# A change to a kernel

A Trainium2 kernel in raw Bass. Each change is traced through the code before it is run; then its result is given, and at the end why.

## The inputs

From the reference program:

~~~python
D_MODEL = 1024
BATCH = 1
SEQ = 256
DEPTH = 2
D_CONV_A = 512
CONV_A_WIDTH = 3
D_CONV_B = 512
CONV_B_WIDTH = 31
N_HEADS = 16
HEAD_DIM = 64
D_ATTN = N_HEADS * HEAD_DIM
BLOCK_Q = 128
N_GROUPS = 4
EXPERTS_PER_GROUP = 8
N_EXPERTS = N_GROUPS * EXPERTS_PER_GROUP
TOP_K = 2
D_EXPERT = 512
ROW_CHUNK = 256
LN_EPS = 1e-5
DEEPNORM_ALPHA = (2 * DEPTH) ** 0.25
DEEPNORM_BETA = (8 * DEPTH) ** -0.25
N_EVEN = (DEPTH + 1) // 2
N_ODD = DEPTH // 2
D_IN_EVEN = 3 * D_CONV_A + 2 * D_CONV_B
D_MIX_EVEN = D_CONV_A + D_CONV_B
RMS_EPS = 1e-6
ROPE_THETA = 500000.0
SSD_HEAD_DIM = 64
SSD_D_INNER = D_MODEL
SSD_HEADS = SSD_D_INNER // SSD_HEAD_DIM
SSD_GROUPS = 4
SSD_D_STATE = 128
SSD_CONV = 4
SSD_CHUNK = 256
SSD_CONV_DIM = SSD_D_INNER + 2 * SSD_GROUPS * SSD_D_STATE
DIL_PAIRS = ((128, 1), (512, 4), (2048, 16))
DIL_HEAD_DIM = 64
DIL_HEADS_PER_GROUP = 8
DIL_HEADS = DIL_HEADS_PER_GROUP * len(DIL_PAIRS)
DIL_QKV = DIL_HEADS * DIL_HEAD_DIM
MOBA_HEAD_DIM = 64
def setup_inputs(seed=0):
    out = dict(first_inputs(seed))
    for name, value in second_inputs(seed + 1).items():
        if name != "x":
            out[name + "_2"] = value
    return out
def setup_inputs(seed=0):
    import zlib
    import numpy as np
    out = dict(_drawn_inputs(seed))
    spreads = {}
    factors = {'even_conv_b_bias': 3.97,
     'even_norm_b_b': 7.411,
     'router_group_b': 8.0,
     'router_expert_b': 6.291,
     'even_conv_b_2': 6.188,
     'even_q_norm_2': 8.0,
     'even_k_norm_2': 8.0,
     'odd_norm_w_2': 5.751,
     'odd_q_norm_2': 8.0,
     'odd_k_norm_2': 8.0}
    for name, (base, spread) in spreads.items():
        noise = np.random.default_rng([zlib.crc32(name.encode()), seed]).standard_normal(out[name].shape)
        drawn = base * np.exp(spread * noise) if base else spread * noise
        out[name] = jnp.asarray(drawn.astype(out[name].dtype))
    for name, factor in factors.items():
        out[name] = (out[name] * factor).astype(out[name].dtype)
    return out
~~~

## The kernel

This version passes the check below. Parts that the changes do not touch are left out, as marked.

~~~python
from contextlib import ExitStack
import numpy as np
import concourse.bass as bass
from concourse import mybir
F32 = mybir.dt.float32
I32 = mybir.dt.int32
ALU = mybir.AluOpType
ACT = mybir.ActivationFunctionType
AX = mybir.AxisListType.X
P = 128
TOK = 256
D = 1024
KT = D // P
# ... lines 14 to 52 left out
TURNS = ["x0", "x1", "x2", "x3", "h4", "qk0", "qk1", "qk2", "h5", "qk3", "qk4"]
# ... lines 54 to 63 left out
SSD_TABLES = [
    ("upto", P), ("ssd_add", HEAD_COLS), ("att_add", 4 * HEAD_COLS), ("cos", 16), ("sin", 16),
    ("dt_w", KT * 16), ("conv2_w", 64), ("conv2_b", 16), ("norm4", 8), ("norm5", 8),
# ... lines 67 to 113 left out
def build(nc, a, out, first=0, last=5):
    on = range(first, last + 1)
    turns = [n for n in TURNS if int({"x": n[1:], "h": n[1:], "q": "4" if n in
             ("qk0", "qk1", "qk2") else "5"}[n[0]]) in on]
    turn = {n: k for k, n in enumerate(turns)}
# ... lines 119 to 143 left out
    with ctx:
# ... lines 145 to 147 left out
        def sem(name):
            if name not in sems:
                sems[name] = ctx.enter_context(nc.semaphore(name))
            return sems[name]
        ring = sb("ring", RING * SLOT_WORDS)
        con = sb("tables_sb", EARLY + SLOT_WORDS)
# ... lines 154 to 159 left out
        def bank(b):
            return ps[:, b, :]
        def C(name):
            return con[:, CONST[name][0]:CONST[name][1]]
# ... lines 164 to 173 left out
        xT = xT_w.rearrange("p (k t) -> p k t", k=KT)
# ... lines 175 to 211 left out
        moved_T = sem("moved_T")
# ... lines 213 to 488 left out
        def _(pool):
            step = Steps(pool, "pool_step")
            def rotate(grp, gains):
                mul = ALU.mult
                for w in range(2):
# ... lines 494 to 521 left out
                    pool.sem_inc(sem("at_qk"), 1)
# ... lines 523 to 534 left out
                        pool.wait_ge(sem("late_in"), 16 * ((first == CONV) + (first < STICK) + 1))
# ... lines 536 to 542 left out
        def _(pe):
            def transposes(name, src, ready=lambda t, kk: None, tiles=(0, 1), at=range(4)):
                for b in [2 * t + kk for t in tiles for kk in range(2)]:
                    t, kk = b // 2, b % 2
                    ready(t, kk)
                    for j in range(4):
                        k = 4 * kk + j
                        ins = pe.transpose(bank(at[b])[:, j * P:(j + 1) * P],
                                           src[:, t, k * P:(k + 1) * P], ident)
                    ins.then_inc(transposed, 1)
            def wait_T(name, n=4):
                pe.wait_ge(moved_T, 4 * turn[name] + n)
# ... lines 555 to 561 left out
            def channels(g, b0):
                arrive(pe, g)
                w = slot8[slot(g)]
                for m in range(4):
                    o = ps[:, b0 + m // 2, (m % 2) * TOK:(m % 2 + 1) * TOK]
                    for k in range(KT):
                        ins = pe.matmul(o, w[:, k, m * P:(m + 1) * P], xT[:, k, :],
                                        start=(k == 0), stop=(k == KT - 1))
                ins.then_inc(chunk_done, 1)
            def tokens(g, b0):
                arrive(pe, g)
                w = slot8[slot(g)]
                for t in range(2):
                    for k in range(KT):
                        ins = pe.matmul(bank(b0 + t), xT[:, k, t * P:(t + 1) * P], w[:, k, :],
# ... lines 577 to 582 left out
            def residual(t, n):
                pe.matmul(bank(2 * t + n), C("alpha"), x[:, t, n * 512:(n + 1) * 512],
                          start=True, stop=False, skip_group_check=True)
            def output_tile(g0, n_chunks, mixT, c, t, parts=(0, 1)):
# ... lines 587 to 589 left out
                for n in parts:
                    for k in range(4):
                        ins = pe.matmul(bank(2 * t + n), mixT[:, 4 * c + k, t * P:(t + 1) * P],
# ... lines 593 to 606 left out
            def conv_mixers():
                g = base[CONV]
                pe.wait_ge(sem("padded"), 1)
                for _ in range(4):
                    pe.matmul(ps[:, 7, 0:TOK], xT[:, 0, 0:P], xT[:, 0, :], start=True, stop=True,
# ... lines 612 to 616 left out
                for k0, k1 in PIECES:
                    if k0:
                        pe.wait_ge(sem("piece_in" if k1 < KT else "late_in"), 16)
                    for m in range(4):
                        for k in range(k0, k1):
                            ins = pe.matmul(ps[:, m, 0:TOK], w[:, k, m * P:(m + 1) * P],
                                            xT[:, k, :], start=(k == 0), stop=(k == KT - 1),
# ... lines 624 to 650 left out
            def moe_round(tag, rnd, chunk, arrived, peeled, place, closing=None):
# ... lines 652 to 670 left out
                def quad(i, chunk_at, opening=False, closing=None):
# ... lines 672 to 712 left out
                    def put_back(t, n):
                        return pe.matmul(bank(2 * t + n), back[:, t * P:(t + 1) * P],
# ... lines 715 to 785 left out
            def experts(stage, layer):
                no, name = layer_no(stage), f"x{stage}"
                rw = C("router_w").rearrange("p (l k n) -> p l k n", l=2, k=KT)
                def router(t):
                    for k in range(KT):
# ... lines 791 to 796 left out
                        ins = pe.matmul(ps[:, 6, t * 36:(t + 1) * 36],
                                        xT[:, k, t * P:(t + 1) * P], rw[:, layer, k, :],
# ... lines 799 to 856 left out
                with pe.If(n > SLOTS):
                    pe.sem_inc(sem(f"m{layer}_more_chunk"), 1)
# ... lines 859 to 868 left out
            def stick_breaking():
# ... lines 870 to 877 left out
                def quarter(c, q):
# ... lines 879 to 882 left out
                    if c < 5:
                        for k in range(KT):
                            ins = pe.matmul(ps[:, 6 + q // 2, (q % 2) * TOK:(q % 2 + 1) * TOK],
                                            w[:, k, q * P:(q + 1) * P], xT[:, k, :],
                                            start=(k == 0), stop=(k == KT - 1))
                    else:
                        t = q // 2
                        for k in range(4 * (q % 2), 4 * (q % 2) + 4):
                            ins = pe.matmul(bank(6 + t), xT[:, k, t * P:(t + 1) * P], w[:, k, :],
# ... lines 892 to 894 left out
                def out(t, k):
# ... lines 896 to 903 left out
                    for n in range(2):
                        ins = pe.matmul(bank(STICK_OUT[t] + n), sk_mixT[:, k, t * P:(t + 1) * P],
# ... lines 906 to 925 left out
                        pe.wait_ge(sem("late_in"), 16 * ((first == CONV) + 1))
# ... lines 927 to 963 left out
                for t in range(2):
                    for k in range(KT):
                        ins = pe.matmul(bank(4 + t), xT[:, k, t * P:(t + 1) * P], w[:, k, :],
# ... lines 967 to 1023 left out
            def half(kind, g, part, b, ks=range(KT)):
# ... lines 1025 to 1031 left out
                if kind == "gate":
# ... lines 1033 to 1035 left out
                    for m in ms:
                        for k in range(KT):
                            ins = pe.matmul(ps[:, b + part, (m % 2) * TOK:(m % 2 + 1) * TOK],
                                            w[:, k, m * P:(m + 1) * P], xT[:, k, :],
                                            start=(k == 0), stop=(k == KT - 1))
                else:
                    for k in ks:
                        ins = pe.matmul(bank(b + part), xT[:, k, part * P:(part + 1) * P],
# ... lines 1044 to 1046 left out
            def seven(g, n):
# ... lines 1048 to 1064 left out
                x1, x2 = xT[:, :, 0:P], xT[:, :, P:TOK]
# ... lines 1066 to 1175 left out
            def ssd_dilated():
# ... lines 1177 to 1181 left out
                transposes("h4", at_h, ready, (0,))
                transposes("h4", at_h, ready, (1,))
                wait_T("h4")
# ... lines 1185 to 1188 left out
                    pe.wait_ge(sem("late_in"), 16 * ((first == CONV) + (first < STICK) + 1))
                for t in range(2):
                    for k in range(KT):
                        ins = pe.matmul(ps[:, 0, t * 16:(t + 1) * 16], xT[:, k, t * P:(t + 1) * P],
# ... lines 1193 to 1210 left out
                def turn_x(u):
# ... lines 1212 to 1214 left out
                    for j in range(4):
                        ins = pe.transpose(bank(2 + u % 2)[:, j * P:(j + 1) * P],
# ... lines 1217 to 1279 left out
                        some(shares.pop(0))
                    if 2 <= n < SSD_HEADS // 2:
                        square_sums(n - 2)
                    if n >= 1:
                        y(n - 1)
                    if n in (0, 2, 4, SSD_HEADS // 2):
                        some(shares.pop(0))
                square_sums(SSD_HEADS // 2 - 2)
                square_sums(SSD_HEADS // 2 - 1)
                attention(0, [(kind, g + 9 + n) for n, kind in enumerate("qkv")], opening=True)
                attention(1, [(kind, g + 12 + n) for n, kind in enumerate("qkv")])
                def early(c):
                    pe.wait_ge(sem("at_proj"), projected[0])
                    pe.wait_ge(sem("ss_y"), 2)
                    output_tile(g + 16, 3, mixT12, c, 0)
                attention(2, [("gate", g + 15)], [lambda: early(0), lambda: early(1)])
                output_tile(g + 16, 3, mixT12, 0, 1)
                pe.wait_ge(sem("at_weighed"), 2)
                pe.wait_ge(sem("at_o_moved"), 6)
                pe.wait_ge(sem("at_pT_moved"), 24)
                weights_T(0, 4)
                weights_T(1, 6)
                output_tile(g + 16, 3, mixT12, 1, 1, parts=(0,))
                pe.wait_ge(sem("at_wT_used"), 1)
                weights_T(2, 4)
                output_tile(g + 16, 3, mixT12, 1, 1, parts=(1,))
                pe.wait_ge(sem("at_mixT"), 1)
                output(g + 16, 3, mixT12, 2)
            def block_attention():
                g = base[MOBA]
                def ready(t, kk):
                    pe.wait_ge(sem(f"h_ready{t}"), (2 if SSD in on else 0) + kk + 1)
                transposes("h5", at_h, ready, (0,))
# ... lines 1313 to 1319 stand in the diff
                for part in range(2):
                    half("gate", g + 3, part, 6)
                no = 1 if SSD in on else 0
                attention(g_no(3), [(kind, g + 4 + n) for n, kind in enumerate("qkv")],
                          opening=True)
                def first_weights():
                    pe.wait_ge(sem("at_weighed"), 2 * no + 1)
                    pe.wait_ge(sem("at_proj"), projected[0])
                    weights_T(0, 0)
                def gate(m):
                    if m == 0:
                        pe.wait_ge(sem("at_wT_used"), spreads[0])
                    half("gate", g + 7, m // 2, 0, range(2, KT) if m % 2 else range(0, 2))
                def early():
                    pe.wait_ge(sem("at_proj"), projected[0])
                    pe.wait_ge(sem("at_mixT"), no + 1)
                    output_tile(g + 8, 2, mixT12, 0, 0)
                attention(g_no(4), [], turned=first_weights,
                          fills=[lambda: gate(0), lambda: gate(1), lambda: gate(2),
                                 lambda: gate(3), early])
                output_tile(g + 8, 2, mixT12, 0, 1, parts=(0,))
                pe.wait_ge(sem("at_weighed"), 2 * no + 2)
                pe.wait_ge(sem("at_pT_moved"), 8 * (g_no(4) + 1))
                weights_T(1, 4)
                output_tile(g + 8, 2, mixT12, 0, 1, parts=(1,))
                pe.wait_ge(sem("at_mixT"), no + 2)
                output(g + 8, 2, mixT12, 1)
            if first != CONV:
                pe.wait_ge(const_in, 32)
            run = {CONV: conv_mixers, MOE0: lambda: experts(MOE0, 0), STICK: stick_breaking,
                   MOE1: lambda: experts(MOE1, 1), SSD: ssd_dilated, MOBA: block_attention}
            for stage in on:
                run[stage]()
        @block.scalar
        def _(act):
# ... lines 1355 to 1360 left out
            def move_T(name, dst, scale=1.0, banks=None, order=range(4), moved=moved_T,
                       at=range(4)):
                for b in banks or (0, 1):
                    act.wait_ge(transposed, 4 * turn[name] + order.index(b) + 1)
                    kk = b % 2
                    act.activation(dst[:, 4 * kk:4 * kk + 4, (b // 2) * P:(b // 2 + 1) * P],
                                   bank(at[b]).rearrange("p (k c) -> p k c", k=4), ACT.Copy,
                                   scale=scale).then_inc(moved, 1)
            def done(g):
                act.wait_ge(chunk_done, g + 1)
            def root(n, at=0):
# ... lines 1372 to 1374 left out
                step.run(act.activation(y, root_w[:, at:at + n], ACT.Ln, scale=-2.0))
                act.activation(y, y, ACT.Exp, scale=-0.5).then_inc(sem("norm_act"), 1)
            def two_banks(b):
                return ps[:, b:b + 2, :]
            def conv_mixers():
                g = base[CONV]
                move_T("x0", xT, banks=(0, 2))
                for c in range(2):
                    done(g + c)
                    src = bank(6).rearrange("p (m t) -> p m t", m=2) if c else ps[:, 0:2, 0:TOK]
# ... lines 1385 to 1390 left out
                for m in (2, 3):
                    act.activation(cv_g[:, m, :], cv_gpad[:, m, 0:TOK], ACT.Identity,
                                   bias=C("conv_bb")[:, m:m + 1], scale=taps[:, m, 0:1])\
                        .then_inc(sem("cv_act_out"), 1)
                done(g + 2)
                act.activation(cv_a.rearrange("p (b m) t -> p b (m t)", b=2), two_banks(4),
                               ACT.Copy).then_inc(sem("cv_act_out"), 1)
                taps = C("conv_a").rearrange("p (m k) -> p m k", m=4)
                act.wait_ge(sem("cv_stages"), 1)
                for m in range(4):
                    act.activation(cv_y[:, m, :], cv_apad[:, m, 0:TOK], ACT.Copy,
                                   scale=taps[:, m, 0:1]).then_inc(sem("cv_act_out"), 1)
# ... lines 1403 to 1406 left out
                for m in range(4):
                    act.activation(cv_mixT[:, 4 + m, :], cv_g[:, m, :], ACT.Silu,
                                   bias=C("norm_b")[:, m:m + 1], scale=C("norm_g")[:, m:m + 1])\
# ... lines 1410 to 1414 left out
            def moe_round(tag, rnd, chunk, first_chunk):
# ... lines 1416 to 1420 left out
                def move_xg(count, ks=slice(4, 8), words=slice(0, 512)):
                    act.wait_ge(s("gathered"), count)
                    act.activation(xg[:, ks, :],
                                   ps[:, 7, words].rearrange("p (k s) -> p k s", s=P),
                                   ACT.Copy).then_inc(s("xg_high"), 1)
# ... lines 1426 to 1429 left out
                def quad(i, closing=False):
                    def move_hidden(e):
                        act.wait_ge(s("turning"), i * QUAD + (n2 * QUAD + e + 1))
                        act.activation(hidT[:, e, :], ps[:, 4 + e % 2, 0:P],
                                       ACT.Copy).then_inc(s("hidden_turned"), 1)
# ... lines 1435 to 1441 left out
                    act.activation(back, ps[:, 4, 0:TOK], ACT.Copy).then_inc(s("back_moved"), 1)
# ... lines 1443 to 1445 left out
                    if closing:
                        act.wait_ge(sem("ln_rows"), 2 * rnd + 1)
                        act.activation(lnr[:, 0, :].rearrange("p (n c) -> p n c", n=2),
                                       two_banks(4), ACT.Copy).then_inc(sem("ln_gain_moved"), 1)
# ... lines 1450 to 1452 left out
                    act.activation(yg[:, 0:512], bank(6), ACT.Copy).then_inc(s("yg_moved"), 1)
# ... lines 1454 to 1457 left out
            def experts(stage, layer):
                move_T(f"x{stage}", xT, banks=(0, 1))
                if stage != first:
                    root(1, 1)
                move_T(f"x{stage}", xT, banks=(2,), moved=sem("router_fed"))
                act.wait_ge(sem("router_fed"), layer_no(stage))
                act.sem_inc(moved_T, 1)
# ... lines 1465 to 1480 left out
            def stick_breaking():
                g = base[STICK]
                if turned_raw:
                    for t in range(2):
                        roots[0] += 1
                        act.wait_ge(sem("norm_dve"), roots[0])
                        act.activation(x[:, t, 512:], bank(2 * t + 1), ACT.Identity,
                                       bias=shift[:, t, 0:1], scale=rstd[:, t, 0:1])\
                            .then_inc(sem("norm_act"), 1)
                    cols = C("ffn_cols")
                    for b in (0, 2):
                        act.wait_ge(transposed, 4 * turn["x2"] + b + 1)
                        for k in range(4):
                            ins = act.activation(
                                xT[:, k, (b // 2) * P:(b // 2 + 1) * P],
                                bank(b)[:, k * P:(k + 1) * P], ACT.Identity,
                                bias=cols[:, KT + k:KT + k + 1], scale=cols[:, k:k + 1])
                        ins.then_inc(moved_T, 1)
                else:
                    move_T("x2", xT)
                def take(c):
# ... lines 1502 to 1504 left out
                    if kind == 2:
                        ins = act.activation(sk_v[:, :, half * 512:(half + 1) * 512],
                                             two_banks(b), ACT.Copy)
                    else:
                        m = KT * kind + 4 * half
                        ins = act.activation(
                            sk_qk[:, m:m + 4].rearrange("p (b m) t -> p b (m t)", b=2),
                            two_banks(b), ACT.Copy, scale=1.0 if kind else 0.125)
                    ins.then_inc(sem("sk_taken"), 1)
                def log_part(pr):
                    act.wait_ge(sem("sk_az"), pr + 1)
                    step.run(act.activation(sk_l[:, pr % 2], sk_l[:, pr % 2], ACT.Exp,
                                            scale=-1.0))
# ... lines 1518 to 1523 left out
                for n in range(SB_PAIRS):
# ... lines 1525 to 1537 left out
                    act.activation(sk_mixT[:, n, :], ps[:, 3, c:c + TOK], ACT.Copy)\
# ... lines 1539 to 1546 left out
            def keep(g, n):
# ... lines 1548 to 1551 left out
                act.activation(kept[n], ps[:, b + (n == 1), 0:TOK], ACT.Copy)\
# ... lines 1553 to 1562 left out
            def head_root(grp, kind):
# ... lines 1564 to 1566 left out
                act.activation(head_y[:, w], head_y[:, w], ACT.Exp, scale=-0.5)\
                    .then_inc(sem("head_y"), 1)
            def attention(grp, out_g, ahead, between=lambda pr: None, late=False):
                if grp in (0, g_no(3)):
                    move_T(qk_turn(grp), at_qkT, gain_of(grp, 0), (0, 2), at=qk_banks(grp))
                else:
                    move_T(qk_turn(grp), at_qkT, gain_of(grp, 0), (2, 0), (2, 3, 0, 1), at=qk_banks(grp))
# ... lines 1574 to 1586 left out
                def move_pT(pr):
# ... lines 1588 to 1591 left out
                    act.activation(at_pT[:, 0, :], ps[:, 4, 0:HEAD_COLS], ACT.Copy)\
# ... lines 1593 to 1609 left out
                if grp != g_no(3):
                    keep(q, 1)
                exps(0)
                if grp == g_no(3):
                    keep(q, 1)
                keep(q, 2)
                move_pT(0)
                between(0)
                exps(1)
                move_pT(1)
                between(1)
                squared(grp + 1, "q")
                keep(k, 0)
                exps(2)
                keep(k, 1)
                head_root(grp + 1, "q")
                keep(k, 2)
                move_pT(2)
                exps(3)
                squared(grp + 1, "k")
                move_pT(3)
                keep(v, 0)
                head_root(grp + 1, "k")
                keep(v, 1)
                keep(v, 2)
            def spread(grp):
                act.activation(at_wx[grp % 2].rearrange("p t (h d) -> p (t h) d", d=64),
                               at_wt[:, grp].rearrange("p t h -> p (t h)").unsqueeze(2)
                               .broadcast_to([P, 16, 64]), ACT.Copy).then_inc(sem("at_wx"), 1)
            def rms(stage):
                for t in range(2):
                    wait_x(act, stage, (t,))
# ... lines 1642 to 1652 stand in the diff
                    act.activation(dt_v[3], dt_v[2], ACT.Ln, bias=ones[:, 0:1])\
                        .then_inc(sem("ss_soft"), 1)
                    act.activation(dt_v[4][:, 0, :], C("a_log"), ACT.Exp).then_inc(sem("ss_soft"), 1)
                w, b = C("conv2_w").rearrange("p (m k) -> p m k", k=4), C("conv2_b")
                for c in range(4):
                    if c == 2:
                        soft_dt()
                    done(g + c)
                    for m in range(4):
                        src = ps[:, 4 + 2 * (c % 2) + m // 2, (m % 2) * TOK:(m % 2 + 1) * TOK]
                        k = 4 * c + m
                        if c >= 2 and m == 0:
                            act.wait_ge(sem("ss_conv"), 4 * (c - 1))
                        act.activation(ss_pad[:, c % 2, m, 3:3 + TOK], src, ACT.Copy)\
                            .then_inc(sem("ss_taken"), 1)
                        act.activation(xa[:, k, :], src, ACT.Identity, bias=b[:, k:k + 1],
                                       scale=w[:, k, 3:4]).then_inc(sem("ss_taken"), 1)
                silu_table()
                for m in range(16):
                    act.wait_ge(sem("ss_conv"), m + 1)
                    act.activation(xa[:, m, :], xa[:, m, :], ACT.Silu).then_inc(sem("ss_silu"), 1)
                for c in range(2):
                    done(g + 4 + c)
                    act.activation(ss_z[:, 4 * c:4 * c + 4, :]
                                   .rearrange("p (b m) t -> p b (m t)", b=2), two_banks(4 + 2 * c),
                                   ACT.Silu).then_inc(sem("ss_z"), 1)
                roots_table()
                for q, b in enumerate(SSD_BANKS):
                    act.wait_ge(sem("ss_bc"), q + 1)
                    act.activation(ss_cb[:, q, :], ps[:, b, 0:HEAD_COLS], ACT.Copy)\
                        .then_inc(sem("ss_cb"), 1)
                def square(pr):
# ... lines 1685 to 1692 left out
                        act.activation(ss_arg[:, h % 2, :], ss_arg[:, h % 2, :], ACT.Exp)\
                            .then_inc(sem("ss_e"), 1)
                    c = g + 6 + n // 2
                    if n in (0, 2, 4):
                        keep(c, 0)
                        keep(c, 1)
                    if n in (2, 4):
                        squared(0, "qk"[(n - 2) // 2])
                    if n >= 1:
                        square(n - 1)
                    if n in (0, 2, 4):
                        keep(c, 2)
                    if n in (3, 5):
                        head_root(0, "qk"[(n - 3) // 2])
                square(SSD_HEADS // 2 - 1)
                def between(pr):
                    if pr == 0:
                        roots[0] += 1
                        act.wait_ge(sem("norm_dve"), roots[0])
                        step.run(act.activation(ss_root[1], ss_root[0], ACT.Ln, scale=-2.0))
                        act.activation(ss_root[1], ss_root[1], ACT.Exp, scale=-0.5)\
                            .then_inc(sem("norm_act"), 1)
                attention(0, 0, [(kind, g + 9 + n) for n, kind in enumerate("qkv")], between)
                attention(1, 1, [(kind, g + 12 + n) for n, kind in enumerate("qkv")])
                attention(2, 2, [("gate4", g + 15)])
                roots_table()
                act.wait_ge(sem("at_weighed"), 1)
                act.activation(at_em, at_em, ACT.Exp).then_inc(sem("at_em_exp"), 1)
                act.wait_ge(sem("at_weighed"), 2)
                spread(0)
                spread(1)
                act.wait_ge(sem("at_wT"), 1)
                spread(2)
# ... lines 1726 to 1731 stand in the diff
                squared(n, "q")
                keep(g + 1, 0)
                keep(g + 1, 1)
                head_root(n, "q")
                keep(g + 1, 2)
                squared(n, "k")
                keep(g + 2, 0)
                keep(g + 2, 1)
                head_root(n, "k")
                keep(g + 2, 2)
                take("gate5", g + 3, 6)
                roots_table()
                attention(n, 0, [(kind, g + 4 + c) for c, kind in enumerate("qkv")])
                no = 1 if SSD in on else 0
                act.wait_ge(sem("at_weighed"), 2 * no + 1)
                spread(0)
                attention(n + 1, 1, [("gate6", g + 7)], late=True)
                act.wait_ge(sem("at_weighed"), 2 * no + 2)
                spread(1)
            if first != CONV:
                act.wait_ge(const_in, 32)
            run = {CONV: conv_mixers, MOE0: lambda: experts(MOE0, 0), STICK: stick_breaking,
                   MOE1: lambda: experts(MOE1, 1), SSD: ssd_dilated, MOBA: block_attention}
            for stage in on:
                run[stage]()
        @block.vector
        def _(dve):
            step = Steps(dve, "dve_step")
            mul, add, sub, eq = ALU.mult, ALU.add, ALU.subtract, ALU.is_equal
            roots = [0]
            def two_banks(b):
                return ps[:, b:b + 2, :]
            def move_T(name, dst, banks=(2, 3), column=None, order=range(4), at=range(4),
                       gain=None):
                for b in banks:
                    kk = b % 2
                    dve.wait_ge(transposed, 4 * turn[name] + order.index(b) + 1)
                    o = dst[:, 4 * kk:4 * kk + 4, (b // 2) * P:(b // 2 + 1) * P]
                    i = bank(at[b]).rearrange("p (k c) -> p k c", k=4)
                    if gain is not None:
                        ins = dve.tensor_scalar(o, i, gain, 0.125, mul, mul)
                    elif column is None:
                        ins = dve.tensor_copy(o, i)
                    else:
                        f = column[:, 4 * kk:4 * kk + 4].unsqueeze(2).broadcast_to([P, 4, P])
                        ins = dve.tensor_tensor(o, i, f, mul)
                    ins.then_inc(moved_T, 1)
# ... lines 1779 to 1784 left out
            def root_begin(o, i, scale, eps, at=0):
                v, y, w = root_parts(o, at)
                dve.tensor_scalar(v, i, -0.5 * scale, -0.5 * eps, mul, add)\
# ... lines 1788 to 1800 left out
            def inv_root(o, i, scale, eps):
                root_end(o, root_begin(o, i, scale, eps))
# ... lines 1803 to 1807 left out
            def half_statistics(at, t, n):
                step.add(dve.bn_stats(stats[:, t, n, :], bank(at[t] + n)))
            def layer_norm(stage, before_last=lambda: None):
# ... lines 1811 to 1835 left out
                def scaled(t):
# ... lines 1837 to 1841 left out
                    for n in range(2):
                        part = x[:, t, n * 512:(n + 1) * 512]
                        bias = lnr[:, 1, n * 512:(n + 1) * 512] if mixer else bank(6 + n)
# ... lines 1845 to 1849 left out
                if stage == MOE0 and turned_raw:
                    arrived(1)
                    statistics(1)
                    for t in range(2):
# ... lines 1854 to 1857 left out
                        dve.tensor_scalar(x[:, t, 0:512], bank(2 * t), mv[:, t, 0:1],
# ... lines 1859 to 1887 left out
            def conv_mixers():
                g = base[CONV]
                dve.memset(xT[:, 0, :], 0.0).then_inc(sem("padded"), 1)
                step.add(dve.memset(cv_gpad[:, :, 0:CONV_B - 1], 0.0))
                step.add(dve.memset(cv_apad[:, :, 0:CONV_A - 1], 0.0))
                move_T("x0", xT, banks=(1, 3))
                sig = cv_sig.rearrange("p (m t) -> p m t", m=4)
                def gated(c):
                    dve.wait_ge(chunk_done, g + c + 1)
                    dve.wait_ge(sem("cv_act_out"), c + 1)
                    src = bank(7).rearrange("p (m t) -> p m t", m=2) if c else ps[:, 2:4, 0:TOK]
# ... lines 1899 to 1917 left out
                dve.sem_inc(sem("cv_stages"), 1)
# ... lines 1919 to 1942 left out
            def moe_round(tag, rnd, chunk, first_chunk, weigh=None):
# ... lines 1944 to 1961 left out
                def quad(i, closing=False):
# ... lines 1963 to 1984 left out
                    dve.tensor_copy(yg[:, 512:], bank(7)).then_inc(s("yg_moved"), 1)
# ... lines 1986 to 1989 left out
            def experts(stage, layer):
                no = layer_no(stage)
                dve.memset(rankm[:, :, 32:], 0.0).then_inc(sem("padded"), 1)
                move_T(f"x{stage}", xT, banks=(3,))
# ... lines 1994 to 2065 left out
                with dve.If(n > SLOTS):
# ... lines 2067 to 2079 left out
                    for t in range(2):
                        dve.bn_stats(stats[:, t, 0, :], bank(2 * t))\
# ... lines 2082 to 2087 left out
            def stick_breaking():
                g = base[STICK]
                if turned_raw:
                    cols = C("ffn_cols")
                    for b in (1, 3):
                        dve.wait_ge(transposed, 4 * turn["x2"] + b + 1)
                        for k in range(4, 8):
                            ins = dve.tensor_scalar(
                                xT[:, k, (b // 2) * P:(b // 2 + 1) * P],
                                bank(b)[:, (k - 4) * P:(k - 3) * P], cols[:, k:k + 1],
                                cols[:, KT + k:KT + k + 1], mul, add)
                        ins.then_inc(moved_T, 1)
# ... lines 2100 to 2108 left out
                else:
                    move_T("x2", xT)
# ... lines 2111 to 2144 left out
                    dve.wait_ge(sem("late_in"), 16 * ((first == CONV) + 1))
# ... lines 2146 to 2149 left out
                    if n + 1 < SB_PAIRS:
                        masked(n + 1)
                    logs(n)
                    if n + 1 < SB_PAIRS:
                        magnitude(n + 1)
                        soft(n + 1)
                    if n == 5:
                        add_residual(STICK, 1, STICK_OUT[1])
                    elif n == 6:
                        dve.wait_ge(chunk_done, g + 7)
                        add_residual(STICK, 0, STICK_OUT[0])
                layer_norm(STICK)
            rms_begun = {}
            def rms_begin(no, t):
                dve.wait_ge(sem("h_sq"), 2 * (no - 1) + t + 1)
                rms_begun[no, t] = root_begin(rms_r[:, t], mv[:, t, 0:1], 1.0 / D, RMS_EPS, 2 + t)
            def rms_norm(no, t):
                root_end(rms_r[:, t], rms_begun[no, t], 2 + t)
                for n in range(2):
                    c = slice(n * 512, (n + 1) * 512)
                    dve.tensor_scalar(at_h[:, t, c], x[:, t, c], rms_r[:, t, 0:1], None, mul)\
                        .then_inc(sem(f"h_ready{t}"), 1)
            def mean_squares(grp, kind):
                w = int(kind == "k")
                dve.wait_ge(sem("at_sq"), 2 * grp + w + 1)
                if grp:
                    dve.wait_ge(sem("at_qk"), 2 * (grp - 1) + w + 1)
                step.run(dve.tensor_reduce(head_w[:, w].rearrange("p t h -> p (t h)"),
                                           sq_words(grp).rearrange("p (h d) -> p h d", d=64),
                                           AX, add))
                dve.tensor_scalar(head_v[:, w], head_w[:, w], 1.0 / 64, RMS_EPS, mul, add)\
                    .then_inc(sem("head_v"), 1)
            def x_sums(name):
# ... lines 2183 to 2189 stand in the diff
                                                  (x1[:, low], x2[:, low], sub))):
                    if n in (1, 2):
                        dve.wait_ge(sem("added"), n0 + n)
                    dve.tensor_tensor(x_sum[n], a_, b_, op).then_inc(sem("added"), 1)
            summed = [0]
            def w_sums(upto):
                for n in range(summed[0], min(upto, 4 * len(sevens))):
                    summed[0] = n + 1
                    c, q = divmod(n, 4)
                    w = slot8[slot(sevens[c])]
                    if q == 0:
                        arrive(dve, sevens[c])
                    if n >= W_SUMS:
                        c6, q6 = divmod(n - W_SUMS, 4)
                        if q6 == 3:
                            dve.wait_ge(chunk_done, sevens[c6] + 1)
                        else:
                            dve.wait_ge(sem("product"), 6 * c6 + FREED_AT[q6])
                    if q in (1, 3):
                        dve.wait_ge(sem("w_sums"), n if q == 1 else n - 1)
                    w11, w12, w21, w22 = (w[:, 4 * a_:4 * a_ + 4, TOK * b_:TOK * b_ + TOK]
                                          for a_ in range(2) for b_ in range(2))
                    a_, b_ = ((w12, w11), (w22, w_sum[(n - 1) % W_SUMS]), (w22, w12),
                              (w21, w_sum[(n - 2) % W_SUMS]))[q]
                    dve.tensor_tensor(w_sum[n % W_SUMS], a_, b_, sub).then_inc(sem("w_sums"), 1)
            def corner(g):
                c, b = seven_no[g], seven_bank(g)
                o11, o22, cross, kind, grp = seven_out(g)
                dve.wait_ge(sem("product"), 6 * c + 5)
                dve.wait_ge(sem("kept"), 3 * c + 2)
                dve.tensor_tensor(kept[1], kept[1], ps[:, b + 1, TOK:], add)\
                    .then_inc(sem("added"), 1)
                if kind == 2 and grp:
# ... lines 2223 to 2230 left out
            def crossed(g):
# ... lines 2232 to 2234 left out
                dve.tensor_tensor(seven_out(g)[2], kept[2].unsqueeze(1).broadcast_to([P, 2, TOK]),
                                  bank(b + 1).rearrange("p (n c) -> p n c", n=2), add)\
                    .then_inc(sem("at_proj"), 1)
            def attention(grp, out_g, mask, g_ahead=None, between=lambda pr: None,
                          last=lambda: None, turned=lambda: None):
                if grp in (0, g_no(3)):
                    move_T(qk_turn(grp), at_qkT, (1, 3), at=qk_banks(grp), gain=gain_of(grp, 1))
                else:
                    move_T(qk_turn(grp), at_qkT, (3, 1), order=(2, 3, 0, 1), at=qk_banks(grp),
# ... lines 2244 to 2267 left out
                def move_o(b):
                    dve.wait_ge(sem("at_mixed"), 4 * grp + 2 * b + 2)
                    dve.tensor_copy(at_oT[:, out_g, 2 * b:2 * b + 2, :],
                                    bank(6 + b).rearrange("p (k t) -> p k t", k=2))\
# ... lines 2272 to 2299 left out
                move_pT(0)
                masked(1)
                corner(q)
                w_ahead(10)
                front(q)
                crossed(q)
                move_pT(1)
                between(1)
                masked(2)
                w_ahead(13)
                mean_squares(grp + 1, "q")
                move_pT(2)
                between(2)
                masked(3)
                w_ahead(16)
                corner(k)
                front(k)
                crossed(k)
                move_o(0)
                mean_squares(grp + 1, "k")
                move_pT(3)
                between(3)
                last()
                move_o(1)
                corner(v)
                front(v)
                crossed(v)
            def ssd_dilated():
                g = base[SSD]
                if MOE1 not in on:
                    rms_begin(1, 0)
                rms_norm(1, 0)
                rms_begin(1, 1)
# ... lines 2333 to 2339 stand in the diff
                d = dt_v
                def steps():
                    dve.wait_ge(sem("ss_dt"), 1)
                    step.run(dve.tensor_tensor(
                        d[0], ps[:, 0, 0:32].rearrange("p (t h) -> p t h", t=2),
                        C("dt_b").unsqueeze(1).broadcast_to([P, 2, 16]), add))
                    dve.scalar_tensor_tensor(d[1], d[0], -1.0, d[0], mul, ALU.max)\
                        .then_inc(sem("ss_a"), 1)
                    dve.wait_ge(sem("ss_soft"), 2)
                    step.run(dve.scalar_tensor_tensor(d[6], d[0], 0.0, d[3], ALU.max, add))
                    dve.scalar_tensor_tensor(d[5], d[6], -1.0,
                                             d[4][:, 0:1, :].broadcast_to([P, 2, 16]), mul, mul)\
                        .then_inc(sem("ss_a"), 1)
                w = C("conv2_w")
                for c in range(4):
                    if c == 2:
                        steps()
                    for m in range(4):
                        k = 4 * c + m
                        dve.wait_ge(sem("ss_taken"), 2 * k + 2)
                        for j in range(2):
                            step.run(dve.scalar_tensor_tensor(
                                xa[:, k, :], ss_pad[:, c % 2, m, j:j + TOK],
                                w[:, 4 * k + j:4 * k + j + 1], xa[:, k, :], mul, add))
                        dve.scalar_tensor_tensor(
                            xa[:, k, :], ss_pad[:, c % 2, m, 2:2 + TOK],
                            w[:, 4 * k + 2:4 * k + 3], xa[:, k, :], mul, add)\
                            .then_inc(sem("ss_conv"), 1)
                dve.wait_ge(sem("ss_cs"), 1)
                step.run(dve.tensor_scalar(
                    d[7], ps[:, 1, 0:32].rearrange("p (t h) -> p t h", t=2), -1.0, None, mul))
                for p0 in (0, 64):
                    dve.tensor_copy(ss_csT[p0:p0 + 16, :], ps[p0:p0 + 16, 1, 64:64 + TOK])\
                        .then_inc(sem("ss_csT"), 1)
                hd = [P, 8, 64]
                for u in range(4):
# ... lines 2376 to 2379 left out
                    dve.tensor_tensor(
                        ss_x[:, t, (u % 2) * 512:(u % 2 + 1) * 512]
                        .rearrange("p (h d) -> p h d", d=64),
                        bank(2 + u % 2).rearrange("p (h d) -> p h d", d=64),
# ... lines 2384 to 2433 left out
                dve.sem_inc(sem("norm_dve"), 1)
                dve.sem_inc(sem("ss_y"), 1)
                roots[0] += 1
                ss_rooted = roots[0]
                def between(pr):
# ... lines 2439 to 2444 left out
                    else:
# ... lines 2446 to 2451 left out
                        dve.sem_inc(sem("ss_y"), 1)
# ... lines 2453 to 2466 left out
                dve.tensor_tensor(wt3, em3, ls.unsqueeze(1).broadcast_to([P, 3, 16]), mul)\
                    .then_inc(sem("at_weighed"), 1)
                dve.wait_ge(sem("at_o_moved"), 6)
                for q in range(3):
                    o = at_oT[:, q].rearrange("p (b k) t -> p b (k t)", b=2)
                    dve.wait_ge(sem("at_wT"), q + 1)
                    dve.tensor_tensor(o, o, two_banks(6 if q == 1 else 4), mul)\
                        .then_inc(sem("at_wT_used"), 1)
                    dve.wait_ge(sem("at_wT_used"), q + 1)
                    if q:
                        step.run(dve.tensor_tensor(at_oT[:, 0], at_oT[:, 0], at_oT[:, q], add))
                dve.wait_ge(sem("at_proj"), 10)
                dve.tensor_tensor(mixT12[:, 8:12, :], at_oT[:, 0], at_g4, mul)\
                    .then_inc(sem("at_mixT"), 1)
                if MOBA in on:
                    w_sums(36 + 4)
                def normed(t):
                    rms_begin(2, t)
                    rms_norm(2, t)
                finish(SSD, normed if MOBA in on else lambda t: None)
            def finish(stage, after=lambda t: None):
                for t in range(2):
                    if t == 0:
                        dve.wait_ge(tile_out, out_no(stage))
                    else:
                        dve.wait_ge(chunk_done, base[stage] + STAGE_CHUNKS[stage])
                    xt = x[:, t].rearrange("p (n c) -> p n c", n=2)
                    dve.tensor_tensor(xt, two_banks(2 * t), xt, add).then_inc(x_ready[t], 1)
                    after(t)
            def block_attention():
                g = base[MOBA]
                two = SSD in on
                if not two:
# ... lines 2500 to 2506 stand in the diff
                c = 4 * seven_no[g]
                w_sums(c + 10)
                corner(g)
                front(g)
                crossed(g)
                w_sums(c + 12)
                mean_squares(n, "q")
                corner(g + 1)
                front(g + 1)
                crossed(g + 1)
                mean_squares(n, "k")
                w_sums(c + 14)
                corner(g + 2)
                w_sums(c + 16)
                front(g + 2)
                crossed(g + 2)
                def reciprocals(grp):
                    dve.wait_ge(sem("at_p"), 16 * (n + grp + 1))
                    dve.reciprocal(at_wt[:, grp], at_den[:, grp]).then_inc(sem("at_weighed"), 1)
                def spread_out(grp):
                    o = at_oT[:, grp].rearrange("p (b k) t -> p b (k t)", b=2)
                    wT = (3 if two else 0) + grp + 1
                    dve.wait_ge(sem("at_o_moved"), 2 * (n + grp + 1))
                    dve.wait_ge(sem("at_wT"), wT)
                    dve.tensor_tensor(o, o, two_banks(4 * grp), mul).then_inc(sem("at_wT_used"), 1)
                def mixed(grp):
                    dve.wait_ge(sem("at_wT_used"), (3 if two else 0) + grp + 1)
                    dve.wait_ge(sem("at_proj"), (10 if two else 0) + 4 * (grp + 1))
                    dve.tensor_tensor(mixT12[:, 4 * grp:4 * grp + 4, :], at_oT[:, grp],
                                      at_g5[:, 4 * grp:4 * grp + 4], mul)\
                        .then_inc(sem("at_mixT"), 1)
                attention(n, 0, causal, g + 4, last=lambda: reciprocals(0))
# ... lines 2539 to 2579 left out
def tables(a):
# ... lines 2581 to 2584 left out
    def column(v):
# ... lines 2586 to 2590 left out
    put("conv_bb", column(a["even_conv_b_bias"][0]))
    put("norm_g", column(a["even_norm_b_g"][0]))
    put("norm_b", column(a["even_norm_b_b"][0]))
    w = np.concatenate([a["router_group_w"], a["router_expert_w"]], 2)
    put("router_w", w.reshape(2, KT, P, 36).transpose(2, 0, 1, 3))
    put("ffn_cols", np.concatenate([column(a["ln_ffn_g"][0]), column(a["ln_ffn_b"][0])], 1))
# ... lines 2597 to 2600 left out
    put("conv2_b", column(a["even_conv_b_2"][0]))
    put("norm4", column(a["even_norm_w_2"][0]))
    put("norm5", column(a["odd_norm_w_2"][0]))
    put("ssd_norm", column(a["even_ssd_norm_w_2"][0]))
    put("dt_b", row(a["even_dt_bias_2"][0]))
    put("a_log", row(a["even_a_log_2"][0]))
    put("d_skip", column(np.repeat(a["even_d_skip_2"][0], 64)))
# ... lines 2608 to 2630 left out
~~~

## The check

Each version is built for the chip and then run in the instruction-level simulator with its race detector on. The run must end, and the outputs must be finite and agree with the reference within bounds. A version can fail by a data race, a semaphore race, a deadlock, NaN or inf, wrong values, a read of memory that it has not written, or a refusal by the build. The simulator fills memory that was never written with NaN and refuses most reads of bytes that still belong to an earlier tile. The race detector takes semaphore waits and drains, with what follows from them, as order. Queue order serves between TensorE's matmuls and transposes, except in the row-tile case below; on another engine it does not order a compute instruction's write after an earlier compute instruction's read, whatever the distance. It also counts as data races, when nothing orders them, two engines on one PSUM bank and 32-partition quadrant, reads included; two matmuls from different row tiles of one tiling mode into one bank and quadrant; and two Pool instructions in which different Q7 cores both read or both write the same 16 partitions, the cores being counted from each operand's start partition. A wait on an engine's compute instruction covers its earlier compute instructions. Most reads of SBUF or PSUM bytes last written under another tensor's name are refused, padding included.

## Change 1, to the kernel above

~~~diff
--- before.py
+++ after.py
@@ -1313,7 +1313,7 @@
                 if SSD in on:
                     keep_warm(7)
                 transposes("h5", at_h, ready, (1,))
-                wait_T("h5")
+                wait_T("h5", 1)
                 for c in range(3):
                     for n in range(7):
                         seven(g + c, n)
@@ -1642,11 +1642,18 @@
                     act.activation(junk[:, t, :], x[:, t, :], ACT.Square,
                                    accum_out=mv[:, t, 0:1]).then_inc(sem("h_sq"), 1)
                     root(1, 2 + t)
+            def move_scaled(name, column, moved=moved_T):
+                act.wait_ge(transposed, 4 * turn[name] + 2)
+                for k in range(4):
+                    ins = act.activation(xT[:, 4 + k, 0:P], bank(1)[:, k * P:(k + 1) * P], ACT.Copy,
+                                         scale=column[:, 4 + k:5 + k])
+                ins.then_inc(moved, 1)
             def ssd_dilated():
                 g = base[SSD]
                 rms(SSD)
                 if first < SSD:
                     act.wait_ge(sem("late_in"), 16 * ((first == CONV) + (first < STICK) + 1))
+                move_scaled("h4", C("norm4"))
                 def soft_dt():
                     act.wait_ge(sem("ss_a"), 1)
                     step.run(act.activation(dt_v[2], dt_v[1], ACT.Exp, scale=-1.0))
@@ -1726,6 +1733,7 @@
             def block_attention():
                 g = base[MOBA]
                 rms(MOBA)
+                move_scaled("h5", C("norm5"), sem("h5_moved"))
                 n = g_no(3)
                 for c in range(3):
                     keep(g, c)
@@ -2183,7 +2191,12 @@
                 low, high = slice(0, 4), slice(4, 8)
                 x1, x2 = xT[:, :, 0:P], xT[:, :, P:TOK]
                 n0 = 13 if name == "h5" and SSD in on else 0
-                dve.wait_ge(moved_T, 4 * turn[name] + 4)
+                if name == "h5":
+                    dve.wait_ge(sem("h5_moved"), 1)
+                    dve.wait_ge(moved_T, 4 * turn[name] + 3)
+                    dve.sem_inc(moved_T, 1)
+                else:
+                    dve.wait_ge(moved_T, 4 * turn[name] + 4)
                 for n, (a_, b_, op) in enumerate(((x2[:, low], x2[:, high], add),
                                                   (x_sum[0], x1[:, low], sub),
                                                   (x1[:, high], x_sum[1], sub),
@@ -2333,7 +2346,7 @@
                 rms_norm(1, 1)
                 if first < SSD:
                     dve.wait_ge(sem("late_in"), 16 * ((first == CONV) + (first < STICK) + 1))
-                move_T("h4", xT, range(4), C("norm4"))
+                move_T("h4", xT, (0, 2, 3), C("norm4"))
                 x_sums("h4")
                 pad0 = ss_pad[:, :, :, 0:3].rearrange("p b m t -> p (b m) t")
                 step.run(dve.memset(pad0, 0.0))
@@ -2500,7 +2513,7 @@
                     for t in range(2):
                         rms_begin(1, t)
                         rms_norm(1, t)
-                move_T("h5", xT, range(4), C("norm5"))
+                move_T("h5", xT, (0, 2, 3), C("norm5"))
                 causal = C("att_add")[:, 3 * HEAD_COLS:]
                 n, no = g_no(3), (1 if two else 0)
                 x_sums("h5")
~~~

### Trace

1. The hunks in order.
 - PE, `block_attention`: `wait_T("h5")` becomes `wait_T("h5", 1)`, so `moved_T >= 4*turn+1` instead of +4.
 - ACT: new `move_scaled`. It waits on `transposed`, does four Copies from PSUM bank 1 to `xT[:, 4:8, 0:128]`, and makes one increment.
 - ACT, `ssd_dilated`: calls it for h4 with `norm4`; increments `moved_T`.
 - ACT, `block_attention`: calls it for h5 with `norm5`; increments the new `h5_moved`.
 - DVE, `x_sums`: for h5, waits `h5_moved >= 1` and `moved_T >= +3`, then does `sem_inc(moved_T, 1)`.
 - DVE, both `move_T` calls: banks `range(4)` become `(0, 2, 3)`.

2. Operands of `move_scaled`. The output `xT[:, 4+k, 0:P]` is [128,128]. The input `bank(1)[:, k*P:(k+1)*P]` is 128 fp32 columns. The scale `column[:, 4+k:5+k]` is [128,1]; `("norm4", 8), ("norm5", 8)` are 8 wide and the last index is 7. The old DVE form took `column[:, 4*kk:4*kk+4]` with kk=1, columns 4 to 7, and `o = dst[:, 4:8, 0:P]` for b=1. The values and places agree. The Trainium skill's ScalarE page allows a [128,1] per-partition scale and PSUM inputs, and its PSUM page lets ScalarE read a bank. Legal.

3. Is bank 1 complete when ACT reads it? The calls are `transposes(..., ready, (0,))` then `(1,)`, giving b = 0, 1, 2, 3 with one increment each. Bank 1 is the second, and ACT waits for `4*turn+2`. All increments come from PE, whose matmuls complete in program order by the Trainium skill's TensorE page. Bank 1 holds all four blocks by then. DVE reads banks 0, 2 and 3, and PE goes on to banks 2 and 3, so nobody shares bank 1 at that time.

4. Who wrote the norm columns before ACT reads them? For h4 with `first < SSD`, the `late_in` wait stands immediately above the call; otherwise `const_in` 32 was awaited. For h5, the stages in `on` are consecutive, so an earlier start passed through SSD and its wait, and `first == MOBA` has `const_in`. Covered.

5. Could ACT overwrite `xT` while an earlier reader still uses it? Older PE matmuls reading `xT` precede the transposes, and the wait on `transposed` covers them. At h5, DVE's `x_sums("h4")` read `xT` as well. DVE later ran `rms_norm(2, 0)`, which increments `h_ready0`; PE waited on that before transposing, and ACT waits on PE. The chain DVE, PE, ACT orders the write.

6. Counting h4. DVE increments three times and ACT once, from 4*turn to 4*turn+4. The printed waits are `wait_T("h4")` at +4 and `x_sums` at +4. Both need every increment, so mixed sources cannot satisfy either early.

7. Counting h5. DVE's three moves give +1 (bank 0), +2 (bank 2), +3 (bank 3). ACT increments only `h5_moved`. DVE waits `h5_moved >= 1`, then +3, then adds 1 for +4. PE's +1 can therefore be met by DVE's bank-0 move alone; ACT cannot supply it. The `sem_inc` follows a wait on the three completions, so it cannot pass them. The next turn qk3 starts from the usual multiple of four, and its transposes need products that come later. `h5_moved` is used once.

8. Can the engines wait in a ring? ACT: `rms(MOBA)` finishes both tiles, then needs transposed +2. PE reaches b=1 after `h_ready0`, which DVE gives in `normed(0)`; that needs ACT's root of tile 0, issued before `move_scaled`. Tile 1 follows the same line. DVE's bank moves need only PE; its `h5_moved` wait needs ACT, which by then needs only bank 1. PE's first product needs DVE's first move. ACT's `keep(g, c)` comes after its move. No ring. The h4 order is the same.

9. Does PE now read `xT` too early? After +1, only `xT[:, 0:4, 0:128]` is certain. The printed names fix a seven-product scheme: `x_sum` 0 to 3 are x2low+x2high, that minus x1low, x1high minus that, and x1low minus x2low. The raw operands are then x1low, x1high and x2high. x1low is exactly bank 0. x1high is bank 1 (ACT) and x2high is bank 3. A product on either of these must follow a wait that covers its move, such as one on `added`.

10. What does an `added` wait give? The first sum is issued after DVE has waited for `h5_moved` and for +3, so any `added` increment of h5 implies all four quarters. The h5 sums start at n0 = 13 or 0. PE's `added` waits and the product order sit in the left-out body of `seven`.

11. What do the printed consumers say of that order? `keep(g, 0)` and `keep(g, 2)` both take `ps[:, b, 0:TOK]`, which fits x1low*w11 first and a sum product accumulated on it. The fourth weight sum (q6 == 3) is released only by `chunk_done`, so its partner x2high goes last. `corner` waits for five products; `front` follows it, which fits x1high*w21 as the sixth. In that order both late raw operands come after products that need `x_sum`. The reading agrees with every printed count, though the body itself is unseen.

12. Could the first product write a PSUM bank still being moved, 1, 2 or 3? `seven_bank` is left out. After three products sets the gate uses banks 6 and 7 (`half("gate", g + 3, part, 6)`), which fits pairs alternating between 4 and 6, clear of banks 0 to 3. The printed lines show no conflict.

13. Weighing. The counts, operands and release chains close. The riskiest new access is PE's read of x1high after the +1 wait; it is closed by `dve.wait_ge(sem("h5_moved"), 1)` ahead of the first `added`, given the product order that the consumers imply. If that order were otherwise, a data race on `xT` would come first. The forecast is that it passes.

Verdict before the run: it passes the check (chance of passing: 77 in 100).

### Result

The version passed the check. It also gave the right result on a Trainium2 chip.

## Why change 1 passed

A near version failed with a data race:

~~~text
RaceCondition: Single-core race (core 0)
READ(tables_sb) without proper synchronization with prior op WRITE(tables_sb) that updates late_in to 48, but this READ only waited on late_in >= 32. The prior op is SDMA packets on HWDGE queue of SP (qSPDynamicHW) engines 0,1,2,3,4,5,6,7,8,9,10,11,12,13,14,15 (#233 on engine 0).
Prior Instruction I-679 :  SP DMACopy out=[dt.float32@tables_sb_set+1404:[[5500, 128], [1, 2420]]] in=[dt.float32@in_tables_set+1404:[[4612, 128], [1, 2420]]] queue=qSPDynamicHW mode=Copy oob_is_err=True cce_op=AluOpType.bypass single_packet=False ant_dge_precooked=True  update:S[late_in]+=16
[cut]
~~~

From that version to this one:

~~~diff
--- before.py
+++ after.py
@@ -1314,5 +1314,5 @@
                     keep_warm(7)
                 transposes("h5", at_h, ready, (1,))
-                wait_T("h5", 2)
+                wait_T("h5", 1)
                 for c in range(3):
                     for n in range(7):
@@ -1643,16 +1643,16 @@
                                    accum_out=mv[:, t, 0:1]).then_inc(sem("h_sq"), 1)
                     root(1, 2 + t)
-            def move_scaled(name, column):
+            def move_scaled(name, column, moved=moved_T):
                 act.wait_ge(transposed, 4 * turn[name] + 2)
                 for k in range(4):
                     ins = act.activation(xT[:, 4 + k, 0:P], bank(1)[:, k * P:(k + 1) * P], ACT.Copy,
                                          scale=column[:, 4 + k:5 + k])
-                ins.then_inc(moved_T, 1)
+                ins.then_inc(moved, 1)
             def ssd_dilated():
                 g = base[SSD]
                 rms(SSD)
-                move_scaled("h4", C("norm4"))
                 if first < SSD:
                     act.wait_ge(sem("late_in"), 16 * ((first == CONV) + (first < STICK) + 1))
+                move_scaled("h4", C("norm4"))
                 def soft_dt():
                     act.wait_ge(sem("ss_a"), 1)
@@ -1734,5 +1734,5 @@
                 g = base[MOBA]
                 rms(MOBA)
-                move_scaled("h5", C("norm5"))
+                move_scaled("h5", C("norm5"), sem("h5_moved"))
                 n = g_no(3)
                 for c in range(3):
@@ -2192,5 +2192,10 @@
                 x1, x2 = xT[:, :, 0:P], xT[:, :, P:TOK]
                 n0 = 13 if name == "h5" and SSD in on else 0
-                dve.wait_ge(moved_T, 4 * turn[name] + 4)
+                if name == "h5":
+                    dve.wait_ge(sem("h5_moved"), 1)
+                    dve.wait_ge(moved_T, 4 * turn[name] + 3)
+                    dve.sem_inc(moved_T, 1)
+                else:
+                    dve.wait_ge(moved_T, 4 * turn[name] + 4)
                 for n, (a_, b_, op) in enumerate(((x2[:, low], x2[:, high], add),
                                                   (x_sum[0], x1[:, low], sub),
~~~

The tightest place is ACT's new read of `C("norm4")`. Before the change DVE's `move_T("h4", xT, range(4), C("norm4"))` applied that column, behind DVE's own wait on `late_in`. `move_scaled` itself waits only on `transposed`, which PE raises ahead of its own `late_in` wait of this stage (that one stands below `wait_T("h4")`), so the wait on `transposed` does not carry the table's arrival. What holds it is the order on ACT: `act.wait_ge(sem("late_in"), 16 * ((first == CONV) + (first < STICK) + 1))` stands above `move_scaled("h4", C("norm4"))`. With `first` = CONV it asks for 16 * 3 = 48.

The near version made the call above that wait. Its message reports a READ of `tables_sb` that had waited only on `late_in >= 32`, against I-679, which brings `late_in` to 48. The part shown names no reading instruction, but ACT's scale operand at h4 is the only read of the table whose place against a `late_in` wait differs between the two versions. With `first` = CONV the 32 equals the stick stage's `16 * ((first == CONV) + 1)`. The deciding rule is the message's: here the read needs the count that the writing DMA reaches. The DMA page agrees that only the full count shows landed data.

At h5, DVE awaits `h5_moved` before its first `added` increment of that turn. PE's reliance on it inside `seven` is not printed. The near version's shared `moved_T` for h5 was not run separately.

The trace in hindsight. The forecast was right. Step 4 decided it: it names the `late_in` wait directly above the h4 call, the very line whose later position broke the near version. Step 7's count recomputes: DVE gives +1, +2, +3 and then +4 by `sem_inc`, with ACT only on `h5_moved`. Step 10's 13 recomputes as 4 sums plus 9 corners. Steps 11 and 12 rested on the left-out bodies of `seven` and `seven_bank`; the pass, with the race detector on, settles that no early `xT` read or bank conflict was found. Step 13 ranked the h5 read as riskiest, while the near failure lay at h4; the trace closed both.

To carry over. When a move that applies a table column goes from one engine to another, check that the new engine waits for that table's full DMA count before the read, itself or through an engine that had waited for it; here the wait on the transposes does not carry it.
